# A change to a kernel

A Trainium2 kernel in raw Bass. Each change is traced through the code before it is run; then its result is given, and at the end why.

## The inputs

From the reference program:

~~~python
D_MODEL = 1024
BATCH = 1
SEQ = 128
DEPTH = 1
DEC_BATCH = 1
DEC_SEQ = 2048
PAST_LEN = 128
GRID_W = 64
D_HYENA = 512
D_RET = 512
N_RET_HEADS = 4
RET_HEAD_DIM = D_RET // N_RET_HEADS
RET_CHUNK = 128
SHORT_CONV = 3
FILTER_EMB = 33
FILTER_HIDDEN = 64
N_EXPERTS = 16
EC_CAPACITY_FACTOR = 2
D_EXPERT = 1024
ROPE_BASE = 10000.0
EPS = 1e-6
IN_COLS = 3 * D_HYENA + 4 * D_RET + 2 * D_MODEL
kernel_name = "hybrid_hyena_retention_ec_dit_step"
F32 = jnp.float32
~~~

The reference program's inputs, by name, type and shape:

~~~text
x_prompt: float32 [1, 128, 1024]
x_sample: float32 [1, 2048, 1024]
state_ret_fwd: float32 [1, 1, 4, 128, 128]
state_ret_bwd: float32 [1, 1, 4, 128, 128]
c: float32 [1, 1024]
c_ctx: float32 [1024]
w_mod: float32 [1, 1024, 6144]
b_mod: float32 [1, 6144]
norm1_g: float32 [1, 1024]
w_in: float32 [1, 1024, 5632]
hy_conv_w: float32 [1, 3, 1536]
hy_conv_b: float32 [1, 1536]
hy_f_w1: float32 [1, 33, 64]
hy_f_b1: float32 [1, 64]
hy_f_freq: float32 [1, 64]
hy_f_w2: float32 [1, 64, 64]
hy_f_b2: float32 [1, 64]
hy_f_w3: float32 [1, 64, 1024]
hy_decay: float32 [1, 1024]
hy_bias: float32 [1, 512]
ret_decay_fwd: float32 [1, 4]
ret_decay_bwd: float32 [1, 4]
ret_gn_g: float32 [1, 512]
w_hy_o: float32 [1, 512, 1024]
w_ret_o: float32 [1, 512, 1024]
w_out: float32 [1, 1024, 1024]
norm2_g: float32 [1, 1024]
w_router: float32 [1, 1024, 16]
w_e_gate: float32 [1, 16, 1024, 1024]
w_e_up: float32 [1, 16, 1024, 1024]
w_e_down: float32 [1, 16, 1024, 1024]
norm_f_g: float32 [1024]
~~~

## The kernel

This version passes the check below. Parts that the changes do not touch are left out, as marked.

~~~python
import numpy as np
import concourse.bass as bass
from concourse import mybir
from contextlib import ExitStack
F32 = mybir.dt.float32
I32 = mybir.dt.int32
BF16 = mybir.dt.bfloat16
F32R = mybir.dt.float32r
ALU = mybir.AluOpType
ACT = mybir.ActivationFunctionType
AX = mybir.AxisListType
P = 128
DM = 1024
KT = DM // P
LAT, CTX = 2048, 128
NLAT = LAT // P
NT = NLAT + 1
TOK = LAT + CTX
DH = 512
CB = DH // P
HEADS, HD = 4, 128
NE, CAP, CCAP = 16, 2 * LAT // 16, 2 * CTX // 16
FH = 64
N2, K1 = 32, 64
PAIRS = K1 // 2
EPS = 1e-6
GRID_W = 64
class Steps:
    def __init__(self, sem, steps):
        self.sem = sem
        self.steps, self.k, self.next = list(steps), len(steps), 0
        assert len(set(self.steps)) == self.k
    def give(self, eng):
        eng.sem_inc(self.sem, 2 * self.k)
    def at(self, rnd, step):
        return (rnd + 2) * self.k + self.steps.index(step) + 1
    def inc(self, step):
# ... lines 38 to 43 stand in the diff
        for h in range(2):
# ... lines 45 to 55 left out
    sb = lambda n, sh, dt=F32: ctx.enter_context(nc.sbuf_tensor(f"{phase}_{n}", sh, dt))
    pb = lambda n, sh: ctx.enter_context(nc.psum_tensor(f"{phase}_{n}", sh, F32))
    def sem(n):
        s["own"].append(s["stack"].enter_context(nc.semaphore(f"{phase}_{n}")))
        return s["own"][-1]
# ... lines 61 to 64 left out
        for sem in each if isinstance(each, list) else [each]:
            sp.sem_inc(sem, HAD)
def retire(sp, s):
    for sem in s["last"]:
        sp.sem_clear(sem)
def take(v, k):
    return bass.ds(v, k)
def constants():
# ... lines 73 to 102 left out
    for p in range(PAIRS):
        for b in range(2):
            kk = 2 * p + b
            ph = -2 * np.pi * (n2[:, None] * (kk + 0.5) / 4096 + n2[:, None] * k2[None, :] / N2)
            cs, sn = np.cos(ph), np.sin(ph)
# ... lines 108 to 150 left out
def phase_filters(nc, d, s):
    CH, WB = 12, 3
# ... lines 153 to 157 left out
    with ExitStack() as ctx:
        sb, pb, sem, counted = makers(nc, ctx, s, "filters")
        wm = sb("wm", [P, WB, KT, 512])
        arg = sb("arg", [P, TOK])
        rnd = sb("rnd", [P, TOK])
        hid1 = sb("hid1", [P, TOK])
# ... lines 164 to 167 left out
        dec = sb("dec", [P, 4, DH])
# ... lines 169 to 176 left out
        parts = sb("parts", [P, 2, 512])
# ... lines 178 to 182 left out
        bmod = sb("bmod", [2, 6 * DM])
# ... lines 184 to 189 stand in the diff
        ls, lc, lz, ld = sem("ld_cond"), sem("ld_mod"), sem("ld_layer1"), sem("ld_filter")
# ... lines 191 to 194 left out
        AL = counted("act_layer", ["a0", "a1", "a2", "a3", "a4", "s0", "a5", "s1", "a6", "s2", "a7", "s3", "a8", "s4",
                                   "a9", "s5", "s6", "s7", "s8", "s9"])
        VL = counted("dve_layer", [f"{x}{n}" for n in range(10) for x in ("r", "q", "a", "b", "c", "m")])
        PM, AM = counted("pe_mod", ["parts"]), counted("act_mod", ["parts"])
# ... lines 199 to 201 left out
        VT = counted("dve_taps", ["taps"])
# ... lines 203 to 214 stand in the diff
                    sp.dma_start(w2[r2:r2 + 64, 64 * h:64 * h + 64], d["f_w2"]).then_inc(lz, 16)
                sp.dma_start(cond[:], d["cond"]).then_inc(ls, 16)
                sp.dma_start(sel[:], d["sel"]).then_inc(lc, 16)
                def chunk(t):
                    if t >= WB:
                        sp.wait_ge(PM.sem, PM.at(t - WB, "parts"))
# ... lines 221 to 226 left out
                for n in range(2):
# ... lines 228 to 230 left out
                    sp.dma_start(dec[:, n + 1, :], d["decay"][n:n + 1, :].partition_broadcast(P)).then_inc(ld, 16)
                sp.dma_start(bmod[:], d["b_mod"].partition_broadcast(2)).then_inc(lc, 16)
# ... lines 233 to 236 left out
                for p in range(NP):
                    if p in PARTS and PARTS[p] + WB < CH:
                        chunk(PARTS[p] + WB)
                    if p % 2 == 1:
# ... lines 241 to 246 stand in the diff
                            n, k = PIECES[m]
                            sp.dma_start(s["w_early"][:, m].rearrange("p (a b) -> p a b", b=512), d["w_qkvg"][n, :, k:k + 2, :])\
# ... lines 249 to 256 stand in the diff
                sp.wait_ge(AS.sem, AS.at(N2 + 1, "spec"))
# ... lines 258 to 261 left out
            def _(pe):
# ... lines 263 to 273 left out
                    pe.wait_ge(AM.sem, AM.at(t - 1, "parts"))
# ... lines 275 to 279 left out
                    pe.wait_ge(AM.sem, AM.at(t, "parts"))
# ... lines 281 to 323 left out
                for p in range(NP):
# ... lines 325 to 331 left out
                    if p == COLUMNS_AT:
                        pe.wait_ge(GR.sem, GR.at(3, "row"))
                        pe.wait_ge(AR.sem, AR.at(4, "row"))
                        for m in range(2 * KT):
# ... lines 336 to 341 stand in the diff
                    for h in range(2):
                        mm = pe.matmul(ps[:, r, :], cf[:, 256 * h + P * r:256 * h + P * r + P], taps[:, (N2 + h) % 4, :],
                                       start=(h == 0), stop=(h == 1))
                    mm.then_inc(*PS.inc("spec"))
            @block.scalar
# ... lines 347 to 352 stand in the diff
                act.wait_ge(bar, 4)
                def argument(n):
# ... lines 355 to 357 left out
                    act.activation(arg[:, at:at + m], pa[:, b, 0:m], ACT.Identity,
                                   bias=fb[:, n // 5:n // 5 + 1], scale=fcol[:, 1:2]).then_inc(*AL.inc(f"a{n}"))
# ... lines 360 to 364 left out
                def envelope(t):
# ... lines 366 to 368 left out
                    act.activation(env[:, t % 4, :], dec[:, which, :], ACT.Exp, scale=negt[:, t:t + 1]).then_inc(*AE.inc("env"))
# ... lines 370 to 377 left out
                    act.wait_ge(PM.sem, PM.at(t, "parts"))
# ... lines 379 to 413 left out
                for t in range(N2 + 2):
                    if t + 3 < N2 + 2:
                        envelope(t + 3)
                    spectrum(t)
                    if t % 2 and t // 2 in ROWS:
# ... lines 419 to 424 stand in the diff
                    steps.give(v)
# ... lines 426 to 431 stand in the diff
                    at, m = CHUNKS[n % 5]
                    a, r = arg[:, at:at + m], rnd[:, at:at + m]
                    v.wait_ge(AL.sem, AL.at(0, f"a{n}"))
                    v.tensor_scalar(r, a, float(1 / (2 * np.pi)), ROUND, ALU.mult, ALU.add).then_inc(*VL.inc(f"r{n}"))
# ... lines 436 to 460 left out
                v.scalar_tensor_tensor(dec[:], dec[:], -1.0, dec[:], ALU.mult, ALU.max).then_inc(bar, 1)
# ... lines 462 to 468 left out
                for p in range(NP):
                    taps_of(2 * p + 2)
                    taps_of(2 * p + 3)
                    if p == COLUMNS_AT:
                        v.wait_ge(lc, 16 * 4)
                        v.wait_ge(modt, 1)
                        v.tensor_copy(s["shift1"][:], pmt[:, 0:2 * KT].rearrange("p (a b) -> p a b", b=2)).then_inc(modr, 1)
# ... lines 476 to 481 stand in the diff
                g.wait_ge(lc, 16 * 4)
                for t in range(CH):
# ... lines 484 to 489 stand in the diff
    o["xs"] = c(np.concatenate([x["x_sample"][0], x["x_prompt"][0]], 0).reshape(NT, P, DM))
    o["xT"] = c(o["xs"].reshape(NT, P, KT, P).transpose(0, 3, 2, 1).reshape(NT, P, DM))
# ... lines 492 to 518 left out
    rows = {"g": gate, "u": up, "d": x["w_e_down"][0].reshape(NE, KT, P, DM)}
# ... lines 520 to 525 stand in the diff
def merge_gates(sp, d, s, raw, c, n):
    o, k = divmod(n, 2)
    for p in range(2):
        at = DM * p + P * (2 * c + o)
        sp.dma_start(raw[n][:, p], d["w_gates"][:, KT // 2 * k:KT // 2 * k + KT // 2, at:at + P]).then_inc(s["ld_gates_early"][n], 16)
# ... lines 531 to 533 left out
def persistent(nc, ctx):
    sb = lambda n, sh, dt=F32: ctx.enter_context(nc.sbuf_tensor(n, sh, dt))
    sem = lambda n: ctx.enter_context(nc.semaphore(n))
    s = {
        "own": [], "last": [], "stack": ExitStack(), "last_stack": ExitStack(),
        "ident": sb("ident", [P, P]),
        "lg": sb("log_decays", [P, 8]),
# ... lines 541 to 547 left out
        "ld_w_early": [sem(f"ld_w_early{m}") for m in range(EARLY)],
        "ld_x_early": [sem(f"ld_x_early{h}") for h in range(2)],
        "ld_rope_early": [sem(f"ld_rope_early{h}") for h in range(2)],
    }
# ... lines 552 to 557 stand in the diff
    s["sums_early"] = at("gates_sum", [P, 2, 2, KT // 2, P], 75776)
    s["sum_early"] = at("gates_sum1", [P, 2, KT // 2, P], 105472)
    s["rows_early"] = {n: at(f"rows_{n}", half, offset) for n, offset in
                       (("b11", 16384), ("b21", 43008), ("b12", 47360), ("b22", 51712), ("t1", 92416), ("t2", 96768), ("t4", 101120))}
    s["m_early"] = nc.alloc_sbuf_tensor_at("out_mT", [P, 2, KT, P], F32, offset=base + 75776)
# ... lines 563 to 571 left out
def log_decays_vector(v, lg, raw, tmp, done_a, done_v):
# ... lines 573 to 589 left out
def log_decays_scalar(act, tmp, done_a, done_v):
    a, y, w, r = (tmp[:, n, :] for n in range(4))
    act.wait_ge(done_v, 1)
    act.activation(y, a, ACT.Exp, scale=-1.0).then_inc(done_a, 1)
    act.wait_ge(done_v, 2)
    act.activation(r, w, ACT.Ln).then_inc(done_a, 1)
def phase_tokens(nc, d, s):
    with ExitStack() as ctx:
        sb, pb, sem, counted = makers(nc, ctx, s, "tokens")
# ... lines 599 to 605 left out
        qk = sb("qk", [P, 2, 512])
# ... lines 607 to 630 stand in the diff
        ldc, lds, filters_stored = sem("ld_c"), sem("ld_state"), sem("filters_stored")
        early, ldw = s["w_early"], s["ld_w_early"]
        w_act, w_dve = sem("w_high_ready"), sem("w_split")
        xld, rld = s["ld_x_early"], s["ld_rope_early"]
        hst = sem("st_h")
        qst = [sem(f"st_qk{h}") for h in range(2)]
        vst = [sem(f"st_v{h}") for h in range(2)]
# ... lines 638 to 644 stand in the diff
        PB = counted("pe_back", ["q", "k", "v", "g", "qkT", "kvf", "kvb"])
# ... lines 646 to 649 left out
        LOOP = NLAT - 2
        with nc.Block() as block:
# ... lines 652 to 659 stand in the diff
                sp.wait_ge(s["st_mod"], 16)
                sp.wait_ge(s["st_cspec"], 16)
                sp.sem_inc(filters_stored, 1)
                def load_x(t, h):
                    sp.wait_ge(VF.sem, VF.at(t - 2, "xn"))
                    sp.dma_start(x[:, h, :], d["xT"][take(t, 1)]).then_inc(xld[h], 16)
# ... lines 666 to 669 left out
                def stores(t, h, more):
# ... lines 671 to 673 left out
                    sp.dma_start(d["hT"][:, :, take(t * P, P)], hT[:]).then_inc(hst, 16)
# ... lines 675 to 684 left out
                    sp.dma_start(d["gs"][take(t, 1)], gs[:, h, :]).then_inc(vst[h], 16)
                    sp.wait_ge(AB.sem, AB.at(t, "kT"))
                    sp.dma_start(d["qkT"][take(t, 1)], qkT[:, h].rearrange("p a b -> p (a b)")).then_inc(qst[h], 16)
# ... lines 688 to 694 left out
                    else:
                        sp.dma_start(d["kvb"][take(t, 1)], kvb[:, h, :]).then_inc(kst[h], 16)
                for m in range(EARLY, len(PIECES)):
                    n, k = PIECES[m]
                    sp.wait_ge(w_dve, m - EARLY + 1)
                    sp.dma_start(early[:, m % EARLY].rearrange("p (a b) -> p a b", b=512), d["w_qkvg"][n, :, k:k + 2, :])\
# ... lines 701 to 707 stand in the diff
                        stores(i * 2 + h, h, True)
                retire(sp, s)
                for t in range(LOOP, NT):
# ... lines 711 to 713 left out
            def _(pe):
                PF.give(pe)
                PB.give(pe)
                def front(t, h):
                    pe.wait_ge(VF.sem, VF.at(t, "sum"))
# ... lines 719 to 726 stand in the diff
                def back_1(t, h):
                    pe.wait_ge(AF.sem, AF.at(t, "high"))
                    pe.wait_ge(VF.sem, VF.at(t, "low"))
                    pe.wait_ge(VB.sem, VB.at(t - 1, "q"))
                    project(t, h, 0, "q")
                    pe.wait_ge(VB.sem, VB.at(t - 1, "k"))
                    project(t, h, 1, "k")
                def back_2(t, h):
# ... lines 735 to 744 left out
                    for n, name in enumerate(("kvf", "kvb")):
                        pe.wait_ge(GB.sem, GB.at(t, ("vzf", "vzb")[n]))
                        pe.wait_ge(AB.sem, AB.at(t, ("v", "silu")[n]))
                        for e in range(HEADS):
# ... lines 749 to 757 stand in the diff
                        back_2(i * 2 + h, h)
                for t in range(LOOP, NT):
                    back_1(t, t % 2)
                    if t + 1 < NT:
                        front(t + 1, (t + 1) % 2)
                    back_2(t, t % 2)
            @block.scalar
# ... lines 765 to 778 stand in the diff
                    act.activation(wh[:, n, k:k + 2].rearrange("p a b -> p (a b)"), early[:, m % EARLY], ACT.Copy)\
                       .then_inc(w_act, 1)
                def square(t, h, k):
                    act.wait_ge(xld[h], 16 * (k + 1))
                    act.wait_ge(AF.sem, AF.at(t - 1, "h3"))
                    act.wait_ge(VF.sem, VF.at(t - 1, "h7"))
# ... lines 785 to 791 stand in the diff
                    act.wait_ge(VF.sem, VF.at(t - 1, "low"))
                    for m in range(KT // 2):
                        act.activation(hT[:, m, :], xn[:, m, :], ACT.Identity,
                                       bias=s["shift1"][:, m, cond:cond + 1], scale=s["scale1"][:, m, cond:cond + 1])\
# ... lines 796 to 799 left out
                    act.activation(hh[:, h].rearrange("p a b -> p (a b)"), hT[:].rearrange("p a b -> p (a b)"),
                                   ACT.Copy).then_inc(*AF.inc("high"))
                def front(t, h, cond, k):
# ... lines 803 to 815 stand in the diff
                        act.activation(qkT[:, h, n, :], qt[n][:], ACT.Copy).then_inc(*AB.inc(name))
# ... lines 817 to 838 stand in the diff
                    front(i * 2 + 1, 1, 0, i)
                    back_1(i * 2, 0, i)
                    front(i * 2 + 2, 0, 0, i + 1)
                    back_1(i * 2 + 1, 1, i)
                for t in range(LOOP, NT):
                    if t + 1 < NT:
                        front(t + 1, (t + 1) % 2, int(t + 1 == NT - 1), (t + 1) // 2)
                    back_1(t, t % 2, t // 2)
            @block.vector
# ... lines 848 to 857 stand in the diff
                    v.tensor_tensor(flat(wl), early[:, m % EARLY], flat(wh).bitcast(F32), ALU.subtract).then_inc(w_dve, 1)
                def summed(t):
                    v.wait_ge(AF.sem, AF.at(t, "square"))
                    v.wait_ge(VF.sem, VF.at(t - 1, "xn"))
                    v.tensor_reduce(rstd[:], xn[:].rearrange("p a b -> p b a"), mybir.AxisListType.X, ALU.add)\
                     .then_inc(*VF.inc("sum"))
                def turned(t, h, cond):
                    v.wait_ge(hst, 16 * t + HAD)
                    v.wait_ge(AF.sem, AF.at(t - 1, "high"))
                    for m in range(KT // 2, KT):
                        v.tensor_scalar(hT[:, m, :], xn[:, m, :], s["scale1"][:, m, cond:cond + 1],
                                        s["shift1"][:, m, cond:cond + 1], ALU.mult, ALU.add).then_inc(*VF.inc(f"h{m}"))
                def low(t, h):
                    v.wait_ge(AF.sem, AF.at(t, "high"))
                    v.wait_ge(VF.sem, VF.at(t, "h7"))
                    v.wait_ge(PB.sem, PB.at(t - 2, "g"))
                    v.tensor_tensor(hl[:, h].rearrange("p a b -> p (a b)"), hT[:].rearrange("p a b -> p (a b)"),
                                    hh[:, h].rearrange("p a b -> p (a b)").bitcast(F32), ALU.subtract)\
                     .then_inc(*VF.inc("low"))
                def norm(t, h):
                    v.wait_ge(AF.sem, AF.at(t, "sqrt"))
                    v.reciprocal(rstd[:], rstd[:]).then_inc(*VF.inc("rstd"))
                    v.wait_ge(VF.sem, VF.at(t, "rstd"))
                    v.tensor_tensor(xn[:], x[:, h, :].rearrange("p (a b) -> p a b", b=P),
                                    rstd[:].unsqueeze(1).broadcast_to([P, KT, P]), ALU.mult).then_inc(*VF.inc("xn"))
                    v.wait_ge(VF.sem, VF.at(t, "xn"))
                def front(t, h, cond):
                    norm(t, h)
                    turned(t, h, cond)
                    low(t, h)
# ... lines 888 to 905 left out
                def back_1(t, h, k):
                    turn(t, h, k, 0, "q")
                    turn(t, h, k, 1, "k")
                def back_2(t, h, k):
# ... lines 910 to 915 left out
                    for e in range(HEADS):
# ... lines 917 to 919 left out
                        else:
# ... lines 921 to 944 stand in the diff
                front(2, 0, 0)
                back_2(1, 1, 0)
                with v.Fori(1, LOOP // 2, 1) as i:
# ... lines 948 to 952 left out
                for t in range(LOOP, NT):
                    if t + 1 < NT:
                        summed(t + 1)
                    back_1(t, t % 2, t // 2)
                    if t + 1 < NT:
                        front(t + 1, (t + 1) % 2, int(t + 1 == NLAT))
                    back_2(t, t % 2, t // 2)
# ... lines 960 to 967 stand in the diff
                    for n, name in enumerate(("vzf", "vzb")):
                        g.tensor_tensor(vz[:, n, :].rearrange("p (e c) -> p e c", e=HEADS),
                                        vs[:, h, :].rearrange("p (e c) -> p e c", e=HEADS),
                                        zeta[:, 4 * n:4 * n + 4].unsqueeze(2).broadcast_to([P, HEADS, P]), ALU.mult)\
# ... lines 972 to 983 left out
def phase_hyena_in(nc, d, s):
    GR = N2 // 4
    NB = len(COLUMNS)
    with ExitStack() as ctx:
        sb, pb, sem, counted = makers(nc, ctx, s, "hyin")
# ... lines 989 to 992 left out
        raw = sb("w_hy", [P, KT, P])
# ... lines 994 to 996 left out
        wh = sb("w_high", [P, 2, KT, P], F32R)
# ... lines 998 to 1001 left out
        HALF = KT // 2
        staged = [c[:, 0, :], c[:, 1, :], z[:], u[:]]
        PIECES = [(b, HALF * g) for b in range(NB) for g in range(2)]
# ... lines 1005 to 1016 left out
        ldc = sem("ld_hyc")
# ... lines 1018 to 1026 left out
        AZ = counted("act_z", sum([zs[m] + [f"c{m}"] for m in range(2)], []) + zs[2][:NB - 1] + ["c2", zs[2][NB - 1], "c3"])
# ... lines 1028 to 1038 left out
        with nc.Block() as block:
# ... lines 1040 to 1140 left out
            def _(act):
# ... lines 1142 to 1145 left out
                def split(i, m):
                    slot = (3 * i + m) % 2
                    act.wait_ge(wld, i * 48 + 16 * (m + 1))
                    act.wait_ge(PZ.sem, PZ.at(i, "z04") if m == 2 else PZ.at(i - 1, zs[m + 1][4]))
                    act.activation(wh[:, slot].rearrange("p a b -> p (a b)"), raw[:].rearrange("p a b -> p (a b)"),
                                   ACT.Copy).then_inc(*AW.inc(f"w{m}"))
# ... lines 1152 to 1166 left out
                def middle_tap(i, m, name, last):
# ... lines 1168 to 1174 left out
                    act.activation(c[:, m % 2, lo:hi], z[:, lo:hi], ACT.Identity,
                                   bias=conv[:, i:i + 1, m, 3], scale=conv[:, i:i + 1, m, 1]).then_inc(*AZ.inc(f"c{name}"))
# ... lines 1177 to 1202 left out
            def _(v):
# ... lines 1204 to 1207 left out
                def split(i, m):
                    slot = (3 * i + m) % 2
                    v.wait_ge(AW.sem, AW.at(i, f"w{m}"))
                    flat = lambda a: a.rearrange("p a b -> p (a b)")
                    v.tensor_tensor(flat(wl[:, slot]), flat(raw[:]), flat(wh[:, slot]).bitcast(F32), ALU.subtract)\
                     .then_inc(*VW.inc(f"w{m}"))
                def turned(i, g):
                    if g == GR:
                        v.wait_ge(PT.sem, PT.at(i, "TC"))
                        v.wait_ge(cst, 16 * i + HAD)
                        v.tensor_copy(uc[:], pt[:, 0, 0:P]).then_inc(*VT.inc("TC"))
                        return
                    v.wait_ge(PT.sem, PT.at(i, f"T{g}"))
                    v.wait_ge(PS.sem, PS.at(i, f"S{g - 2}") if g >= 2 else PS.at(i - 1, f"S{g + GR - 2}"))
                    v.tensor_copy(ut[:, g % 2, :], pt[:, g % 2, 0:256]).then_inc(*VT.inc(f"T{g}"))
# ... lines 1223 to 1274 left out
def phase_middle(nc, d, s):
# ... lines 1276 to 1281 left out
    with ExitStack() as ctx:
        sb, pb, sem, counted = makers(nc, ctx, s, "middle")
# ... lines 1284 to 1312 left out
        dec = sb("dec5", [P, 8])
        eps = sb("eps5", [P, 1])
# ... lines 1315 to 1317 left out
        rstd = sb("rstd5", [P, 2, HEADS])
        on = sb("on", [P, 2, 512])
        y = sb("y5", [P, 2, 512])
        yT = sb("yT", [P, 2, CB, P])
        lg = s["lg"]
# ... lines 1323 to 1325 left out
        py, pcr, pcy = bank[:, 0:4, :], bank[:, 0:2, :], bank[:, 4, :]
# ... lines 1327 to 1339 left out
        ldc = sem("ld_c5")
        ld = [sem(f"ld_chunk{m}") for m in range(SL)]
        st = [sem(f"st_yret{h}") for h in range(2)]
        ca, cv, cs = sem("decay_act5"), sem("decay_dve5"), sem("consts5")
        PF, PO, PY = counted("pe_scores", ["s"]), counted("pe_o", ["o"]), counted("pe_yT", ["yT"])
        VF = counted("dve_mask", ["p"])
# ... lines 1346 to 1373 left out
                        sp.wait_ge(GB.sem, GB.at(r - SL, "sum"))
# ... lines 1375 to 1487 left out
                        pe.wait_ge(GB.sem, GB.at(r - 1, "sum"))
# ... lines 1489 to 1551 left out
                def front(t):
                    act.wait_ge(PS.sem, PS.at(t, "k"))
                    for b in range(2):
                        act.wait_ge(VS.sem, VS.at(t - 2, f"a{b}"))
                        act.activation(kk[:, t % 2, b, :], pk[:, b, :], ACT.Copy).then_inc(*AS.inc(f"k{b}"))
# ... lines 1557 to 1625 left out
                    v.wait_ge(VB.sem, VB.at(r, "rstd"))
# ... lines 1627 to 1694 left out
                def front(r):
                    m, h = r % SL, r % 2
                    g.wait_ge(ld[m], 80 * (r // SL) + (48 if r == NLAT else 80))
                    g.wait_ge(PO.sem, PO.at(r - 2, "o"))
                    for n, name in enumerate(("qf", "qb")):
                        g.tensor_tensor(qx[:, h, n, :], qkT[:, m, 0, :], xi[:, n].rearrange("p e c -> p (e c)"),
                                        ALU.mult).then_inc(*GF.inc(name))
                def state(r):
                    m, h = r % SL, r % 2
                    g.wait_ge(GB.sem, GB.at(r - 1, "sum"))
# ... lines 1705 to 1739 left out
def phase_merge(nc, d, s):
    BW, PAIR, QUARTERS = MERGE_TOKENS, TOK // 2, 4
    NB = PAIR // BW
    ROUNDS = QUARTERS * NB
    HK = KT // 2
# ... lines 1745 to 1753 left out
        sb, pb, sem, counted = makers(nc, ctx, s, "merge")
        place = lambda n, sh, offset, dt=F32: nc.alloc_sbuf_tensor_at(f"merge_{n}", sh, dt, offset=offset)
        raw = [s["gates_early"][:, n] for n in range(4)] + [s["sum_early"][:], s["sums_early"][:, 0], s["sums_early"][:, 1]]
# ... lines 1757 to 1767 left out
        wh = place("w_gates_high", [P, 7, 2, HK, P], 167552, F32R)
# ... lines 1769 to 2163 left out
    LOOP = NLAT - 2
    with ExitStack() as ctx:
        sb, pb, sem, counted = makers(nc, ctx, s, "out")
# ... lines 2167 to 2170 left out
        wh = sb("w_out_high", [P, KT, DM], F32R)
# ... lines 2172 to 2180 left out
        scale = sb("scale2", [P, 2, DM])
# ... lines 2182 to 2188 left out
        eps = sb("eps6", [P, 1])
# ... lines 2190 to 2197 left out
        PIECES = [(512 * j, k) for j in range(2) for k in range(0, KT, 2)]
        wld = s["ld_w_out_early"] + [sem(f"ld_wout{j}") for j in range(4, len(PIECES))]
        w_act, w_dve = sem("w_high_ready"), sem("w_split")
# ... lines 2201 to 2204 left out
        cv, cw = sem("consts6"), sem("router_cleared")
        PF = counted("pe_proj", ["o"])
        PB, PQ, PR = counted("pe_turn", ["hT"]), counted("pe_router_parts", ["q"]), counted("pe_router", ["r"])
        AF, VF = counted("act_m", ["high"]), counted("dve_m", ["low"])
# ... lines 2209 to 2218 left out
                    sp.wait_ge(VF.sem, VF.at(t - 2, "low"))
# ... lines 2220 to 2282 left out
                    pe.wait_ge(AF.sem, AF.at(t, "high"))
                    pe.wait_ge(VF.sem, VF.at(t, "low"))
# ... lines 2285 to 2337 left out
                def front(t, h, k):
                    act.wait_ge(mld[h], 16 * (k + 1))
                    act.wait_ge(PF.sem, PF.at(t - 2, "o"))
                    act.activation(mh[:, h].rearrange("p a b -> p (a b)"),
                                   mT[:, h].rearrange("p a b -> p (a b)"), ACT.Copy).then_inc(*AF.inc("high"))
                def norm(t, h):
                    act.wait_ge(VA.sem, VA.at(t, "x"))
                    act.activation(junk[:], x[:, h, :], ACT.Square, scale=DM ** -0.5, accum_out=ssq[:, h:h + 1])\
                       .then_inc(*AB.inc("sq"))
                    act.wait_ge(AB.sem, AB.at(t, "sq"))
                    act.activation(ssq[:, h:h + 1], ssq[:, h:h + 1], ACT.Sqrt, bias=eps[:]).then_inc(*AB.inc("std"))
                def turned(t, h):
                    act.wait_ge(PB.sem, PB.at(t, "hT"))
                    act.wait_ge(PR.sem, PR.at(t - 2, "r"))
                    act.activation(hT[:, h, 0:4].rearrange("p a b -> p (a b)"), tp[:, 0:512], ACT.Copy)\
                       .then_inc(*AB.inc("hT"))
# ... lines 2354 to 2393 left out
                def front(t, h):
                    v.wait_ge(AF.sem, AF.at(t, "high"))
                    v.tensor_tensor(ml[:, h].rearrange("p a b -> p (a b)"), mT[:, h].rearrange("p a b -> p (a b)"), mh[:, h].rearrange("p a b -> p (a b)").bitcast(F32),
                                    ALU.subtract).then_inc(*VF.inc("low"))
# ... lines 2398 to 2422 left out
                    v.wait_ge(VB.sem, VB.at(t, "rstd"))
# ... lines 2424 to 2427 left out
                def turned(t, h):
                    v.wait_ge(PB.sem, PB.at(t, "hT"))
                    v.wait_ge(PR.sem, PR.at(t - 2, "r"))
                    v.tensor_copy(hT[:, h, 4:8].rearrange("p a b -> p (a b)"), tp[:, 512:DM]).then_inc(*VB.inc("hT"))
# ... lines 2432 to 2474 left out
RINGS = {"gu": 4, "d": 4}
STAGES = {"gu": 4, "d": KT}
# ... lines 2477 to 2486 left out
        sb, pb, sem, counted = makers(nc, ctx, s, "experts")
        raw = {kind: sb(f"w_raw_{kind}", [P, STAGES[kind], DM]) for kind in STAGES}
        wh = {kind: sb(f"w_high_{kind}", [P, RINGS[kind], DM], F32R) for kind in RINGS}
# ... lines 2490 to 2499 left out
        met = sb("met", [P, 2, 3])
        digit = sb("digit", [P, 2])
        step = sb("step", [P, 2], I32)
# ... lines 2503 to 2508 left out
        ones = sb("ones", [P, 1], BF16)
# ... lines 2510 to 2529 left out
        eps = sb("final_eps", [P, 1])
# ... lines 2531 to 2545 left out
        ldc, stored = sem("ld_c9"), sem("stored_by_out")
# ... lines 2547 to 2579 left out
        EARLY = 7
# ... lines 2581 to 2589 left out
        VF = counted("dve_final", ["one", "eps", "cid"] + [n for b, (t0, t1) in enumerate(BATCHES)
                                                          for n in [f"inv{b}"] + [f"y{t}" for t in range(t0, t1)]] +
                     ["s2", "s0", "rinv2", "o2", "s1", "rinv0", "o0", "rinv1", "o1"])
# ... lines 2593 to 2668 left out
                pe.wait_ge(R1.sem, R1.at(0, "ones"))
# ... lines 2670 to 2777 left out
                def split(e, at):
                    name = STREAM[at]
                    kind, n = place(name)
                    r = n % STAGES[kind]
                    act.wait_ge(rld[kind][r], e * (16 * COUNT[kind] // STAGES[kind]) + 16 * (n // STAGES[kind] + 1))
                    multiplied(act, *back(e, kind, n - RINGS[kind]))
                    act.activation(wh[kind][:, n % RINGS[kind], :], raw[kind][:, r, :], ACT.Copy).then_inc(*AW.inc(name))
# ... lines 2785 to 2789 left out
                def turned(e, h, j):
                    act.wait_ge(PX.sem, PX.at(e, f"x{j}"))
                    if j == 0:
                        act.activation(xh[:, h, :, CAP:SLOTS], px_context, ACT.Copy).then_inc(*AX.inc("c"))
                    act.activation(xh[:, h, 2 * j:2 * j + 2, 0:CAP], px_rows, ACT.Copy).then_inc(*AX.inc(f"x{j}"))
# ... lines 2795 to 2807 left out
                    act.wait_ge(VF.sem, VF.at(0, "eps"))
# ... lines 2809 to 2891 left out
                    v.wait_ge(QC.sem, QC.at(i, "sum"))
                    v.tensor_scalar(met[:, 1, :], pn, float(CCAP), 0.0, ALU.is_ge, ALU.add,
                                    accum_out=digit[:, 1:2]).then_inc(*RB.inc("mc"))
                    v.wait_ge(QB.sem, QB.at(i, "sum"))
# ... lines 2896 to 2898 left out
                    v.tensor_scalar(step[:], digit[:], float(1 << (2 * (DIGITS - 1 - i))), None, ALU.mult).then_inc(*RB.inc("step"))
                    v.wait_ge(RB.sem, RB.at(i, "step"))
# ... lines 2901 to 2979 left out
                def split(e, at):
                    name = STREAM[at]
                    kind, n = place(name)
                    w = n % RINGS[kind]
                    v.wait_ge(AW.sem, AW.at(e, name))
                    v.tensor_tensor(wl[kind][:, w, :], raw[kind][:, n % STAGES[kind], :], wh[kind][:, w, :].bitcast(F32),
                                    ALU.subtract).then_inc(*VW.inc(name))
                def turned(e, h, j):
                    if j == 0:
                        v.wait_ge(AX.sem, AX.at(e, "c"))
                        v.tensor_tensor(xl[:, h, :, CAP:SLOTS], px_context, xh[:, h, :, CAP:SLOTS].bitcast(F32), ALU.subtract)\
                         .then_inc(*VX.inc("c"))
                    v.wait_ge(AX.sem, AX.at(e, f"x{j}"))
                    v.tensor_tensor(xl[:, h, 2 * j:2 * j + 2, 0:CAP], px_rows, xh[:, h, 2 * j:2 * j + 2, 0:CAP].bitcast(F32),
                                    ALU.subtract).then_inc(*VX.inc(f"x{j}"))
# ... lines 2995 to 3236 left out
~~~

## The check

Each version is built for the chip and then run in the instruction-level simulator with its race detector on. The run must end, and the outputs must be finite and agree with the reference within bounds. A version can fail by a data race, a semaphore race, a deadlock, NaN or inf, wrong values, a read of memory that it has not written, or a refusal by the build. The simulator fills memory that was never written with NaN and refuses most reads of bytes that still belong to an earlier tile.

## Change 1, to the kernel above

~~~diff
--- before.py
+++ after.py
@@ -38,6 +38,8 @@
         assert self.steps[self.next % self.k] == step, (self.steps[self.next % self.k], step)
         self.next += 1
         return self.sem, 1
+    def made(self, eng, step):
+        eng.sem_inc(*self.inc(step))
 def in_turn(eng, rounds, looped, front, back):
     front(0, 0)
     with eng.Fori(0, looped // 2, 1) as i:
@@ -184,6 +186,12 @@
         g1n = sb("g1n", [P, KT])
         bias0 = sb("bias0", [1, DH])
         f1 = sb("f1", [P, 2, P])
+        raw = sb("raw", [P, 8])
+        tmp = sb("tmp", [P, 5, 8])
+        expo = sb("expo", [P, 2])
+        x0, squares = hid1[:, 0:DM], hid1[:, DM:2 * DM].rearrange("p (a b) -> p a b", b=P)
+        total, ones, root = (rnd[:, 1408 + P * n:1408 + P * n + P] for n in range(3))
+        eps = rnd[:, 1408 + 3 * P:1409 + 3 * P]
         bank = pb("bank1", [P, 8, 512])
         pa, pt, ps = bank[:, 0:5, :], [bank[:, 0, :], bank[:, 1, :], bank[:, 4, :], bank[:, 5, :]], bank[:, 2:4, :]
         pm, pmt = bank[:, 6, :], bank[:, 7, :]
@@ -203,12 +211,17 @@
         kst = [sem(f"st_kspec{h}") for h in range(2)]
         mod_out, cst = sem("st_mod"), sem("st_cspec")
         cleared, biased = sem("taps_cleared"), sem("taps_unbiased")
+        ldc, ca, cv = sem("ld_decay"), sem("decay_act"), sem("decay_dve")
+        ready, squared, summed, rooted = sem("ones_ready"), sem("x_squared"), sem("x_summed"), sem("x_rooted")
+        folded = sem("x_folded")
         with nc.Block() as block:
             @block.sync
             def _(sp):
                 had(sp, kst)
                 sp.dma_start(zt[:], d["z"]).then_inc(lz, 16)
                 sp.dma_start(fcol[:], d["f_col"]).then_inc(lz, 16)
+                sp.dma_start(raw[:], d["ret_decay"].partition_broadcast(P)).then_inc(ldc, 16)
+                sp.dma_start(expo[:], d["expo"]).then_inc(ldc, 16)
                 sp.wait_ge(bar, 2)
                 for h, (r1, r2) in enumerate(((0, 0), (33, 64))):
                     sp.dma_start(w1[r1:r1 + 33, 64 * h:64 * h + 64], d["f_w1"]).then_inc(lz, 16)
@@ -241,6 +254,8 @@
                         t = 2 * p + 1
                         sp.wait_ge(AS.sem, AS.at(t, "spec"))
                         sp.dma_start(d["kspec"][:, t - 3:t + 1, :], spec[:, t // 4 % 2]).then_inc(kst[t // 4 % 2], 16)
+                    if p == 7:
+                        sp.dma_start(x0, d["xT"][take(0, 1)]).then_inc(s["ld_x_early"][0], 16)
                     if p in (7, 9):
                         sp.wait_ge(PM.sem, PM.at(9 if p == 7 else 10, "parts"))
                         for m in range(4 * (p == 9), 4 + 4 * (p == 9)):
@@ -249,8 +264,8 @@
                               .then_inc(s["ld_w_early"][m], 16)
                     if p == 11:
                         sp.wait_ge(PM.sem, PM.at(11, "parts"))
+                        sp.dma_start(s["x_early"][:, 1, :], d["xT"][take(1, 1)]).then_inc(s["ld_x_early"][1], 16)
                         for h in range(2):
-                            sp.dma_start(s["x_early"][:, h, :], d["xT"][take(h, 1)]).then_inc(s["ld_x_early"][h], 16)
                             sp.dma_start(s["rope_early"][:, h, :], d["rope"][take(h, 1)]).then_inc(s["ld_rope_early"][h], 16)
                 sp.wait_ge(GR.sem, GR.at(CH - 1, "row"))
                 sp.dma_start(d["mod"], mrow[:]).then_inc(mod_out, 16)
@@ -336,6 +351,11 @@
                             mm = pe.transpose(pmt[:, 2 * m:2 * m + 2], mrow[:, P * m:P * m + P], s["ident"][0:2, 0:2])
                         mm.then_inc(modt, 1)
                         pe.wait_ge(modr, 2)
+                    if p == 12:
+                        pe.wait_ge(ready, 2)
+                        pe.wait_ge(folded, 1)
+                        pe.wait_ge(AM.sem, AM.at(CH - 1, "parts"))
+                        pe.matmul(pm[:, 0:P], ones, total, start=True, stop=True).then_inc(summed, 1)
                 for r in range(2):
                     pe.wait_ge(AS.sem, AS.at(N2 - 2 + r, "spec"))
                     pe.wait_ge(VT.sem, VT.at(N2 + 1, "taps"))
@@ -347,6 +367,12 @@
             def _(act):
                 for steps in (AL, AE, AS, AM, AR):
                     steps.give(act)
+                log_decays_scalar(act, tmp, ca, cv)
+                act.wait_ge(cv, 9)
+                act.wait_ge(ldc, 32)
+                for n in range(2):
+                    act.activation(s["zeta"][:, 4 * n:4 * n + 4], s["lg"][:, 4 * n:4 * n + 4], ACT.Exp, scale=expo[:, n:n + 1])
+                act.activation(s["dec"][:], s["lg"][:], ACT.Exp, scale=float(P))
                 act.wait_ge(ls, 16)
                 act.wait_ge(bar, 3)
                 act.activation(scond[:, :, 0:2], cond[:], ACT.Silu).then_inc(silu, 1)
@@ -419,6 +445,9 @@
                         mod_row(ROWS[t // 2])
                     if t % 2 and t // 2 in PARTS:
                         mod_parts(PARTS[t // 2])
+                    if t == N2 - 1:
+                        act.wait_ge(summed, 1)
+                        act.activation(root, pm[:, 0:P], ACT.Sqrt, bias=eps, scale=1.0 / DM).then_inc(rooted, 1)
             @block.vector
             def _(v):
                 for steps in (VL, VT):
@@ -426,6 +455,8 @@
                 v.memset(w1[:], 0.0).then_inc(bar, 1)
                 v.memset(w2[:], 0.0).then_inc(bar, 1)
                 v.memset(scond[:], 0.0).then_inc(bar, 1)
+                v.wait_ge(ldc, 32)
+                log_decays_vector(v, s["lg"], raw, tmp, ca, cv)
                 v.wait_ge(lz, 16 * 6)
                 v.tensor_tensor(fb[:], fcol[:, 0:3:2], fcol[:, 1:2].broadcast_to([P, 2]), ALU.mult).then_inc(bar, 1)
                 def reduced(n):
@@ -476,6 +507,16 @@
                         v.scalar_tensor_tensor(s["scale1"][:], pmt[:, 2 * KT:4 * KT].rearrange("p (a b) -> p a b", b=2), 1.0,
                                                g1n[:].unsqueeze(2).broadcast_to([P, KT, 2]), ALU.add, ALU.mult)\
                          .then_inc(modr, 1)
+                    if p == 11:
+                        v.wait_ge(squared, 1)
+                        v.tensor_reduce(total, squares.rearrange("p a b -> p b a"), mybir.AxisListType.X, ALU.add).then_inc(folded, 1)
+                v.wait_ge(squared, 2)
+                v.tensor_reduce(s["rstd"][:], squares.rearrange("p a b -> p b a"), mybir.AxisListType.X, ALU.add)
+                v.wait_ge(rooted, 1)
+                v.reciprocal(root, root).then_inc(folded, 1)
+                v.wait_ge(folded, 2)
+                v.tensor_tensor(s["xn"][:], x0.rearrange("p (a b) -> p a b", b=P),
+                                root.unsqueeze(1).broadcast_to([P, KT, P]), ALU.mult)
             @block.gpsimd
             def _(g):
                 GR.give(g)
@@ -484,6 +525,21 @@
                     cut = slice(512 * t, 512 * t + 512)
                     g.wait_ge(AR.sem, AR.at(t, "row"))
                     g.tensor_tensor(mrow[:, cut], mrow[:, cut], bmod[:, cut], ALU.add).then_inc(*GR.inc("row"))
+                    if t == 9:
+                        g.memset(ones, 1.0).then_inc(ready, 1)
+                        g.memset(eps, EPS).then_inc(ready, 1)
+                        g.wait_ge(s["ld_x_early"][0], 16)
+                        g.tensor_tensor(squares.rearrange("p a b -> p (a b)"), x0, x0, ALU.mult).then_inc(squared, 1)
+                    if t >= 9:
+                        for m in ((0, 1), (2,), (3,))[t - 9]:
+                            n, k = PIECES[m]
+                            g.wait_ge(PM.sem, PM.at(CH - 1, "parts"))
+                            g.wait_ge(s["ld_w_early"][m], 16)
+                            g.tensor_copy(s["w_high"][:, n, k:k + 2].rearrange("p a b -> p (a b)"), s["w_early"][:, m])
+                g.wait_ge(s["ld_x_early"][1], 16)
+                g.wait_ge(folded, 1)
+                x1 = s["x_early"][:, 1, :]
+                g.tensor_tensor(squares.rearrange("p a b -> p (a b)"), x1, x1, ALU.mult).then_inc(squared, 1)
 def layout(x):
     c = np.ascontiguousarray
     o = {}
@@ -520,6 +576,7 @@
     o["w_stream"] = c(np.stack([rows[n[0]][:, int(n[1])] for n in STREAM], 1).reshape(NE * NS, P, DM))
     return o
 EARLY = 8
+HIGH_EARLY = 4
 TILE_WORDS = 17 * 512
 PIECES = [(n, k) for n in range(4) for k in range(0, KT, 2)]
 MERGE_TOKENS = 272
@@ -552,6 +609,11 @@
     base = nc.sbuf_base
     s["w_early"] = nc.alloc_sbuf_tensor_at("w_early", [P, EARLY, 1024], F32, offset=base)
     s["x_early"] = nc.alloc_sbuf_tensor_at("x_early", [P, 2, DM], F32, offset=base + 4 * TILE_WORDS)
+    at = lambda n, sh, offset, dt=F32: nc.alloc_sbuf_tensor_at(f"tokens_{n}", sh, dt, offset=base + offset)
+    s["w_high"] = at("w_high", [P, 4, KT, 512], 47104, F32R)
+    s["rstd"] = at("rstd", [P, P], 178176)
+    s["xn"] = at("xn", [P, KT, P], 179200)
+    s["zeta"], s["dec"] = at("zeta", [P, 8], 210240), at("dec", [P, 8], 210272)
     at = lambda n, sh, offset: nc.alloc_sbuf_tensor_at(f"merge_{n}", sh, F32, offset=base + offset)
     half = [P, KT // 2, MERGE_TOKENS]
     s["gates_early"] = at("gates", [P, 4, 2, KT // 2, P], 0)
@@ -607,24 +669,19 @@
         sb("early", [P, 2 * DM + 1024])
         x = s["x_early"]
         rope = s["rope_early"][:].rearrange("p a (b c) -> p a b c", b=4)
-        wh = sb("w_high", [P, 4, KT, 512], F32R)
+        sb("early_w_high", [P, 4 * KT * 512])
+        wh, rstd, xn, zeta, dec = (s[n] for n in ("w_high", "rstd", "xn", "zeta", "dec"))
         wl = sb("w_low", [P, 4, KT, 512], F32R)
-        rstd = sb("rstd", [P, P])
+        sb("early_rstd", [P, P])
         ones = sb("ones", [P, P])
-        eps = sb("eps", [P, 1])
-        xn = sb("xn", [P, KT, P])
+        sb("early_xn", [P, KT * P])
+        eps = sb("eps", [P, 8])[:, 0:1]
         hT = sb("hT", [P, KT, P])
         hh = sb("h_high", [P, 2, KT, P], F32R)
         hl = sb("h_low", [P, 2, KT, P], F32R)
         cosm = sb("cosm", [P, 512])
         sinm = sb("sinm", [P, 512])
         gn = sb("gn", [P, 512])
-        raw = sb("raw", [P, 8])
-        lg = s["lg"]
-        tmp = sb("tmp", [P, 5, 8])
-        expo = sb("expo", [P, 2])
-        zeta = sb("zeta", [P, 8])
-        dec = sb("dec", [P, 8])
         squares = pb("squares", [P, 512])[:, 0:P]
         pq = [pb(f"p{n}", [P, 512]) for n in "qkvg"]
         qt = [pb(f"pt{n}", [P, 512]) for n in "qk"]
@@ -638,7 +695,7 @@
         sst = [sem(f"st_state{h}") for h in range(2)]
         kst = [sem(f"st_kvb{h}") for h in range(2)]
         fin = sem("st_final")
-        ca, cv, cs = sem("decay_act"), sem("decay_dve"), sem("consts")
+        cs = sem("consts")
         AF = counted("act_front", ["square", "sqrt"] + [f"h{k}" for k in range(KT // 2)] + ["high"])
         VF = counted("dve_front", ["sum", "rstd", "xn"] + [f"h{k}" for k in range(KT // 2, KT)] + ["low"])
         PF = counted("pe_front", ["sum"])
@@ -652,8 +709,6 @@
             @block.sync
             def _(sp):
                 had(sp, hst, qst, vst, kst, sst)
-                sp.dma_start(raw[:], d["ret_decay"].partition_broadcast(P)).then_inc(ldc, 16)
-                sp.dma_start(expo[:], d["expo"]).then_inc(ldc, 16)
                 sp.dma_start(gn[:], d["ret_gn_g"].partition_broadcast(P)).then_inc(ldc, 16)
                 for h in range(2):
                     sp.wait_ge(s["st_kspec"][h], 16 * 4 + HAD)
@@ -701,7 +756,7 @@
                       .then_inc(ldw[m % EARLY], 16)
                 sp.wait_ge(w_dve, len(PIECES))
                 sp.dma_start(state[:, 0, :], d["state_f"]).then_inc(lds, 16)
-                sp.wait_ge(ldc, 48)
+                sp.wait_ge(ldc, 16)
                 sp.wait_ge(lds, 16)
                 with sp.Fori(0, LOOP // 2, 1) as i:
                     for h in range(2):
@@ -719,8 +774,9 @@
                     pe.wait_ge(AF.sem, AF.at(t - 1, "sqrt"))
                     pe.matmul(squares, ones[:], rstd[:], start=True, stop=True).then_inc(*PF.inc("sum"))
                 def project(t, h, n, name):
-                    pe.wait_ge(w_dve, 4 * n + 4)
                     for k in range(KT):
+                        if isinstance(t, int) and t == 0 and k % 2 == 0:
+                            pe.wait_ge(w_dve, 4 * n + k // 2 + 1)
                         mm = product(pe, pq[n][:], (hh[:, h, k, :], hl[:, h, k, :]), (wh[:, n, k, :], wl[:, n, k, :]),
                                      k == 0, k == KT - 1)
                     mm.then_inc(*PB.inc(name))
@@ -749,9 +805,13 @@
                             mm = pe.matmul(pq[2 + n][:, P * e:P * e + P], qk[:, 1, P * e:P * e + P],
                                            vz[:, n, P * e:P * e + P], start=True, stop=True)
                         mm.then_inc(*PB.inc(name))
-                pe.wait_ge(cs, 2)
-                front(0, 0)
-                with pe.Fori(0, LOOP // 2, 1) as i:
+                PF.made(pe, "sum")
+                for t in range(2):
+                    back_1(t, t)
+                    pe.wait_ge(cs, 2)
+                    front(t + 1, 1 - t)
+                    back_2(t, t)
+                with pe.Fori(1, LOOP // 2, 1) as i:
                     for h in range(2):
                         back_1(i * 2 + h, h)
                         front(i * 2 + (h + 1), 1 - h)
@@ -765,14 +825,6 @@
             def _(act):
                 AF.give(act)
                 AB.give(act)
-                act.wait_ge(cs, 2)
-                def decays():
-                    log_decays_scalar(act, tmp, ca, cv)
-                    act.wait_ge(cv, 9)
-                    for n in range(2):
-                        act.activation(zeta[:, 4 * n:4 * n + 4], lg[:, 4 * n:4 * n + 4], ACT.Exp, scale=expo[:, n:n + 1])\
-                           .then_inc(cs, 1)
-                    act.activation(dec[:], lg[:], ACT.Exp, scale=float(P)).then_inc(cs, 1)
                 def split(m):
                     n, k = PIECES[m]
                     act.wait_ge(ldw[m % EARLY], 16 * (m // EARLY + 1))
@@ -785,7 +837,7 @@
                     act.activation(xn[:].rearrange("p a b -> p (a b)"), x[:, h, :], ACT.Square).then_inc(*AF.inc("square"))
                 def root(t):
                     act.wait_ge(PF.sem, PF.at(t, "sum"))
-                    act.activation(rstd[:], squares, ACT.Sqrt, bias=eps[:], scale=1.0 / DM).then_inc(*AF.inc("sqrt"))
+                    act.activation(rstd[:], squares, ACT.Sqrt, bias=eps, scale=1.0 / DM).then_inc(*AF.inc("sqrt"))
                 def turned(t, h, cond):
                     act.wait_ge(VF.sem, VF.at(t, "xn"))
                     act.wait_ge(hst, 16 * t + HAD)
@@ -803,13 +855,14 @@
                     square(t, h, k)
                     root(t)
                     turned(t, h, cond)
-                def back_1(t, h, k):
+                def gated(t, h, k):
                     act.wait_ge(PB.sem, PB.at(t, "v"))
                     act.wait_ge(vst[h], 32 * k + HAD)
                     act.wait_ge(GB.sem, GB.at(t - 2, "vzb"))
                     act.activation(vs[:, h, :], pq[2][:], ACT.Copy).then_inc(*AB.inc("v"))
                     act.wait_ge(PB.sem, PB.at(t, "g"))
                     act.activation(gs[:, h, :], pq[3][:], ACT.Silu).then_inc(*AB.inc("silu"))
+                def turned_back(t, h, k):
                     act.wait_ge(PB.sem, PB.at(t, "qkT"))
                     act.wait_ge(qst[h], 16 * k + HAD)
                     for n, name in enumerate(("qT", "kT")):
@@ -817,22 +870,21 @@
                     act.wait_ge(PB.sem, PB.at(t, "kvb"))
                     act.wait_ge(kst[h], 16 * k + HAD)
                     act.activation(kvb[:, h, :], pq[3][:], ACT.Copy).then_inc(*AB.inc("kvb"))
-                square(0, 0, 0)
-                split(0)
-                root(0)
-                split(1)
-                split(2)
+                def back_1(t, h, k):
+                    gated(t, h, k)
+                    turned_back(t, h, k)
+                for step in ("square", "sqrt"):
+                    AF.made(act, step)
                 turned(0, 0, 0)
-                for m in range(3, EARLY):
+                AF.made(act, "square")
+                for m in range(HIGH_EARLY, len(PIECES)):
                     split(m)
-                square(1, 1, 0)
-                for m in range(EARLY, len(PIECES)):
-                    split(m)
-                decays()
+                act.wait_ge(cs, 2)
                 root(1)
+                act.wait_ge(w_dve, len(PIECES))
+                gated(0, 0, 0)
                 turned(1, 1, 0)
-                act.wait_ge(w_dve, len(PIECES))
-                back_1(0, 0, 0)
+                turned_back(0, 0, 0)
                 front(2, 0, 0, 1)
                 back_1(1, 1, 0)
                 with act.Fori(1, LOOP // 2, 1) as i:
@@ -848,10 +900,10 @@
             def _(v):
                 VF.give(v)
                 VB.give(v)
-                v.memset(eps[:], EPS).then_inc(cs, 1)
                 def split(m):
                     n, k = PIECES[m]
-                    v.wait_ge(w_act, m + 1)
+                    if m >= HIGH_EARLY:
+                        v.wait_ge(w_act, m + 1 - HIGH_EARLY)
                     if m == 3:
                         v.wait_ge(filters_stored, 1)
                     flat = lambda a: a[:, n, k:k + 2].rearrange("p a b -> p (a b)")
@@ -921,24 +973,22 @@
                             v.wait_ge(VB.sem, VB.at(t - 1, f"s{e}"))
                             v.scalar_tensor_tensor(state[:, 1 - h, cut], state[:, h, cut], dec[:, e:e + 1],
                                                    pq[2][:, cut], ALU.mult, ALU.add).then_inc(*VB.inc(f"s{e}"))
+                for step in ("sum", "rstd", "xn"):
+                    VF.made(v, step)
+                turned(0, 0, 0)
+                split(0)
+                low(0, 0)
+                VF.made(v, "sum")
+                for m in range(1, 3):
+                    split(m)
+                v.memset(eps, EPS).then_inc(cs, 1)
                 v.memset(ones[:], 1.0).then_inc(cs, 1)
-                summed(0)
-                split(0)
-                norm(0, 0)
-                split(1)
-                turned(0, 0, 0)
-                split(2)
-                low(0, 0)
-                for m in range(3, EARLY):
+                for m in range(3, len(PIECES)):
                     split(m)
-                summed(1)
-                for m in range(EARLY, len(PIECES)):
-                    split(m)
-                v.wait_ge(ldc, 48)
-                log_decays_vector(v, lg, raw, tmp, ca, cv)
-                v.wait_ge(cs, 5)
+                norm(1, 1)
                 back_1(0, 0, 0)
-                front(1, 1, 0)
+                turned(1, 1, 0)
+                low(1, 1)
                 back_2(0, 0, 0)
                 summed(2)
                 back_1(1, 1, 0)
@@ -960,8 +1010,7 @@
             @block.gpsimd
             def _(g):
                 GB.give(g)
-                g.wait_ge(cs, 5)
-                g.wait_ge(ldc, 48)
+                g.wait_ge(ldc, 16)
                 def back(t, h, k):
                     g.wait_ge(AB.sem, AB.at(t, "v"))
                     g.wait_ge(PB.sem, PB.at(t - 1, "kvb"))
~~~

### Trace

1. Hunks in order.
- `Steps.made` adds a bare `sem_inc` that counts one step.
- `phase_filters` gains `raw`, `tmp`, `expo` and views inside `hid1` and `rnd`. It also gains the semaphores `ldc, ca, cv, ready, squared, summed, rooted, folded`.
- SP loads the decays and `expo`; tile 0 of x goes to `x0` at p == 7, tile 1 to `x_early[:, 1]` at p == 11.
- PE adds a ones matmul into `pm` (bank 6) at p == 12.
- ACT computes the decays, zeta, dec and `root`.
- DVE adds the decay logs, `total`, `s["rstd"]` and `s["xn"]`.
- GpSimd adds memsets, squares and four `w_high` copies.
- `persistent` places `w_high`, `rstd`, `xn`, `zeta`, `dec`.
- `phase_tokens` loses the decays and tile 0's norm, splits pieces from 4 on ACT, and peels two PE rounds.

2. Do the fixed addresses match the tokens layout? `x_early` starts at 4 * 8704 = 34816. The block `early` of 12288 bytes ends at 47104, the offset of `w_high`. It takes 65536 bytes, to 112640; `w_low` runs to 178176, the offset of `rstd`. The placeholder takes 512 to 178688, `ones` ends at 179200, the offset of `xn`, and that ends at 183296. Then `eps` 32 → 183328, `hT` → 187424, `hh` → 195616, `hl` → 203808, and `cosm`, `sinm`, `gn` → 209952. `zeta` at 210240 and `dec` to 210304 lie above. The addresses agree; `base` is not printed, so the limit cannot be summed.

3. What do the early `w_high` writes hit in filters? Pieces 0 to 3 are n = 0, bytes 47104 to 63488. `wm` is 49152 bytes, `arg` runs to 57856, `rnd` to 66560, `hid1` to 75264. The scratch views start at 57856 + 4 * 1408 = 63488, just past the copies. The tail of `wm` slot 2 is last used by chunk 11, and GpSimd waits `PM.at(CH - 1, "parts")`. `arg` and `rnd` belong to the layers; row 9 comes from ACT, whose queue has the layer steps, with `s9`, in front if that row stands in the p loop. The ROWS table is left out.

4. `x0` and `squares` sit in `hid1`, bytes 66560 to 74752. The load is issued after `AS.at(15, "spec")`, hence after PE has left the layers. `w_early` 0 to 3 are loaded after PM 9, and each copy waits its own `ld_w_early[m]`. These accesses are ordered.

5. The new chain in filters. GpSimd at t = 9: `ready` 2, waits x0, `squared` 1. DVE at p == 11 folds and sets `folded` 1. PE at p == 12 waits ready 2, folded 1, AM 11, and sets `summed`. ACT at t = 31 writes `root`, `rooted` 1. GpSimd after its rows waits `folded` 1, overwrites `squares`, `squared` 2. DVE reduces into `rstd`, waits `rooted`, takes the reciprocal, waits `folded` 2, writes `xn`. Can `folded` 2 arrive before a waiter for 1? PE's wait precedes `summed`, and GpSimd's precedes `squared` 2; both precede the second increment. No cycle shows: GpSimd's wait for PM 11 at t = 9 needs no later GR row in any printed line.

6. Could the matmul into `pm` hit a row product not yet read? It waits AM 11. Whether rows use `pm`, and whether row 11 is issued before p == 12, stands in left-out lines; this stays a doubt.

7. Does `xn` at 179200 hit something live in filters? The sizes seen suggest that filters reaches past it, with `bmod` late in the order. DVE writes `rstd` and `xn` only after `squared` 2, which follows GpSimd's last `bmod` read. Pending stores: the old tokens code wrote `xn` without `filters_stored`, so no store source should be there. The exact buffer is unseen.

8. The decays. `log_decays_vector` has `v.wait_ge(ldc, 32)` before it, and both DMAs are issued before SP's first wait. ACT waits `cv` 9 and `ldc` 32 before zeta. Both semaphores start fresh, and full totals are awaited.

9. Operand rules: GpSimd touches only SBUF. ACT reads PSUM, bias in SBUF. DVE in-place reciprocal has equal input and output. The GpSimd copy into F32R replaces an ACT copy; the Trainium skill does not say how it rounds. `w_low` is the difference from whatever was written, which keeps the split consistent if it does round.

10. Tokens counts. ACT: made square, made sqrt, h0 to h3, high, made square, sqrt from `root(1)`, then `turned(1)`. DVE: made sum, rstd, xn; h4 to h7, low; made sum; rstd, xn from `norm(1, 1)`; h4 to h7, low. PE: made sum, then front(1) and front(2). All match the step lists.

11. Is `made` safe after an engine instruction? `AF.made(act, "square")` follows the activation that signals "high", and `VF.made(v, "sum")` follows `low(0, 0)`. The skill's PSUM page says that a sequencer increment waits only for dispatch of earlier instructions. If `sem_inc` is such an instruction, `AF.at(0, "high")` can be met with the copy to `hh` in flight, read by PE and DVE. Whether this builder's `sem_inc` is ordered behind the engine is not shown; it is the sharpest risk, of the semaphore kind.

12. Deadlock in tokens. PE `back_1(0)` needs `w_dve` 1 to 8, supplied by DVE splits with ACT's pieces from 4 on. DVE waits w_act m - 3: m = 4 waits 1, m = 15 waits 12, and ACT gives 12. `cs` 2 comes before split 3. PE front(1) needs VF sum 1, made already. `root(1)` then frees `norm(1, 1)`. ACT `gated(0)` needs v and g, with `w_dve` 16 reached. `turned(1)` needs `xn` 1 and hst, stored by SP after its piece loads. `turned_back(0)` needs kvb, which needs `silu` from `gated`. DVE `low(1)` waits high 1. It flows.

13. Removed waits. `project` waits on `w_dve` only at t = 0; later rounds follow in PE order. `ldc` falls to 16, for `gn` alone, and SP and GpSimd wait for it. DVE's wait is gone; a DVE read of `gn` is not printed. The `xld` count: tile 0 gives 16, tile 2 gives 32, as `square(2, 0, 1)` expects. `x[:, 0]` is not read for tile 0 any more, since `xn` comes from `x0`.

14. Weighing. Layout, counts and the handshake agree. The doubts are the bare increment behind in-flight work, the unseen use of `pm`, and unseen filters addresses. The riskiest new access is the `xn` write in filters, ordered by `v.wait_ge(squared, 2)` and `v.wait_ge(folded, 2)`. A pass is forecast, with a semaphore race as the main alternative.

Verdict before the run: it passes the check (chance of passing: 60 in 100).

### Result

The version failed with a semaphore race.

~~~text
SemaphoreRace: DVE (I-2821) waits for semaphore $183 tokens_act_front >= 21, which can be met by Activation (I-2473) (incremented it to 15), Activation (I-2474) (incremented it to 16), Activation (I-2478) (incremented it to 17), Activation (I-2479) (incremented it to 18), Activation (I-2480) (incremented it to 19), Activation (I-2481) (incremented it to 20), Activation (I-2485) (incremented it to 21) and also by Activation (I-2473) (incremented it to 15), Activation (I-2474) (incremented it to 16), Activation (I-2478) (incremented it to 17), Activation (I-2479) (incremented it to 18), Activation (I-2480) (incremented it to 19), Activation (I-2481) (incremented it to 20), Activation (I-2486) (incremented it to 22): on hardware the wait may pass after either.
~~~

## Trying a fix

Step 11 found it. I-2485 is the copy counting "high" to 21; I-2486 is `AF.made(act, "square")`, counting 22. DVE's `AF.at(0, "high")` is 21. `VF.made(v, "sum")` repeats the slip, 25 against `low` at 24. Each bare increment needs a preceding wait for that completion.

~~~diff
--- before.py
+++ after.py
@@ -877,4 +877,5 @@
                     AF.made(act, step)
                 turned(0, 0, 0)
+                act.wait_ge(AF.sem, AF.at(0, "high"))
                 AF.made(act, "square")
                 for m in range(HIGH_EARLY, len(PIECES)):
@@ -979,4 +980,5 @@
                 split(0)
                 low(0, 0)
+                v.wait_ge(VF.sem, VF.at(0, "low"))
                 VF.made(v, "sum")
                 for m in range(1, 3):
~~~

Each added wait holds its queue until the in-flight step has counted, so the bare increments 22 and 25 follow 21 and 24 and can no longer stand in for them. The awaited instruction is already issued, so no cycle arises, and no count changes. The other `made` calls follow only `give`. What remains is a fault hidden behind this one: an unseen filters buffer under `xn`, the use of `pm`, or rounding into `w_high`. Chance of passing: 77 in 100.

The patched version passed the check.

The run confirms the cause: with both waits in place the race is gone and no hidden fault shows; the patched version was not run on a chip. The fault is cured. In exchange, `split(4)` on ACT and `split(1)` on DVE now queue behind the awaited completion. "Each bare increment needs" such a wait is too strict: those behind `give` need none, and the two patched need an order that another chain of waits could also give. No run tested the DVE hunk alone.

## Why change 1 failed

An increment that a wait does not count, and that could otherwise stand in for one it counts, must be ordered after that wait or after the increments it counts. The Trainium skill's PSUM page puts semaphore ops on the sequencer, which waits for dispatch only. Before the change, `square(1, 1, 0)` and `summed(1)` counted these steps as engine instructions, behind the earlier ones in a FIFO queue. On a chip `low` or the PE could read an unfinished `hh` and compute wrong values, so harm is possible (not run).

The trace in hindsight. Step 11 quoted the right line, the right threshold and the right readers, then left the order open as "not shown". Step 14 ranked it below a pass. The page that step 11 itself cites lists semaphore ops among sequencer-only instructions and calls such a trailing increment no completion signal.

Step 10 checked the order in which the code writes the counts against the step lists, which does not show that the increments land in that order. Its list puts 21 on "high" and 22 on the second made "square"; with the doubt of step 11 these are two possible last increments for one wait. Step 11 also named the twin, `VF.made(v, "sum")` after `low(0, 0)`. The patched version guards that place too; the message reports only the ACT one.

To carry over. When a change counts a step with a bare `sem_inc` behind an engine instruction that increments the same semaphore, check that the bare increment is ordered after that instruction's increment, for example by a wait on the same engine, or after every wait for that instruction's value. A wait for which neither holds can be met by the bare increment.
